# A change to a kernel

A Trainium2 kernel in raw Bass. Each change is traced through the code before it is run; then its result is given, and at the end why.

## The inputs

From the reference program:

~~~python
D_MODEL = 1024
BATCH = 1
SEQ = 256
DEPTH = 1
HEAD_DIM = 64
MIX_WIDTH = D_MODEL
A_WIDTH = MIX_WIDTH // 2
B_WIDTH = MIX_WIDTH - A_WIDTH
A_HEADS = A_WIDTH // HEAD_DIM
B_HEADS = B_WIDTH // (2 * HEAD_DIM)
DIL_PATTERNS = ((128, 1), (512, 4), (2048, 16))
BAND_BLOCK = 128
Q_BLOCK = 128
N_EXPERTS = 32
TOP_K = 4
D_FF = D_MODEL
SWIGLU_LIMIT = 7.0
SWIGLU_ALPHA = 1.702
MOE_BLOCK = 128
RMS_EPS = 1e-6
ATTN_SCALE = HEAD_DIM ** -0.5
IN_SIZES = (A_WIDTH, A_WIDTH, A_WIDTH, B_WIDTH, B_WIDTH, B_WIDTH)
IN_WIDTH = sum(IN_SIZES)
IN_SPLITS = tuple(int(v) for v in np.cumsum(IN_SIZES)[:-1])
DEPTH_2 = 2
GRID_W = 64
CTX_LEN = 256
N_Q_HEADS = 8
N_KV_HEADS = 2
GQA_GROUP = N_Q_HEADS // N_KV_HEADS
HEAD_DIM_2 = 128
ATTN_WIDTH = N_Q_HEADS * HEAD_DIM_2
KV_WIDTH = N_KV_HEADS * HEAD_DIM_2
ROPE_THETA = 10000.0
ROPE_FREQS = HEAD_DIM_2 // 4
ATTN_SCALE_2 = 1.0 / math.sqrt(HEAD_DIM_2)
GMLP_WIDTH = D_MODEL
GMLP_GROUPS = 4
GMLP_GROUP_DIM = GMLP_WIDTH // GMLP_GROUPS
def setup_inputs(seed=0):
    out = dict(first_inputs(seed))
    for name, value in second_inputs(seed + 1).items():
        if name != "x":
            out[name + "_2"] = value
    return out
def setup_inputs(seed=0):
    import zlib
    import numpy as np
    out = dict(_drawn_inputs(seed))
    spreads = {}
    factors = {'norm1_g': 2.817,
     'a_q_norm_g': 8.0,
     'a_k_norm_g': 8.0,
     'b_q_norm_g': 5.135,
     'b_k_norm_g': 4.755,
     'lambda_q1': 8.0,
     'lambda_q2': 2.914,
     'diff_norm_g': 4.555,
     'b_router': 4.59,
     'b_gate_up': 8.0,
     'b_down': 8.0,
     'ctx_2': 3.116,
     'q_norm_g_2': 8.0,
     'k_norm_g_2': 8.0,
     'conv_b_2': 7.909,
     'conv_norm_b_2': 8.0}
    for name, (base, spread) in spreads.items():
        noise = np.random.default_rng([zlib.crc32(name.encode()), seed]).standard_normal(out[name].shape)
        drawn = base * np.exp(spread * noise) if base else spread * noise
        out[name] = jnp.asarray(drawn.astype(out[name].dtype))
    for name, factor in factors.items():
        out[name] = (out[name] * factor).astype(out[name].dtype)
    return out
~~~

## The kernel

This version passes the check below. Parts that the changes do not touch are left out, as marked.

~~~python
from contextlib import ExitStack, contextmanager
import numpy as np
import concourse.bass as bass
from concourse import mybir
F32 = mybir.dt.float32
I32 = mybir.dt.int32
U32 = mybir.dt.uint32
ALU = mybir.AluOpType
ACT = mybir.ActivationFunctionType
AX = mybir.AxisListType.X
P = 128
D = 1024
KD = D // P
SEQ = 256
TT = SEQ // P
# ... lines 16 to 31 left out
MODW = 384
MOD1 = 6 * D // MODW
MODF = MODW // P
EARLY = 6
# ... lines 36 to 84 left out
def _place():
# ... lines 86 to 88 left out
    after = {("cg", 0): [("h", 3)], ("gu", 0): [("turn", 5)], ("qkv", 4): [("turn", 0)], ("qkv", 5): [("turn", 2)],
             ("out", "gmlp", 0): [("sv", 3)], ("out", "attn", 0): [("avg", H2 - 1)], ("out", "conv", 0): [("var",)],
             ("h", 0): [], ("mu",): [("out", "gmlp", 3)], ("var",): [("mu",)], ("bc", 0): [("out", "attn", 3)], ("bc", 1): [("bc", 0)],
             ("wo", 3): [("bc", 1)]}
# ... lines 93 to 102 left out
    place, done, n = {}, {}, 0
# ... lines 104 to 192 left out
    held, before = {}, {}
    for c in range(CH["total"]):
        s = place_of(c)[0]
        before[c] = held.get(s)
# ... lines 197 to 221 left out
CST = {}
def _cst():
    c = 0
    for name, n in (("ident", 128), ("ones", 128), ("tri", 128), ("iota", 2 * CAP), ("iotae", NE), ("index", 1), ("lane", 1), ("fold", 32), ("pairsel", 2), ("cos", 128),
# ... lines 226 to 232 left out
class Signals:
# ... lines 234 to 237 left out
    def sem(self, name):
        if name not in self.sems:
            self.sems[name] = self.ctx.enter_context(self.nc.semaphore(name))
        return self.sems[name]
    def mark(self, name, *keys, inc=1):
        name = self.prefix + name
        self.count[name] = self.count.get(name, 0) + inc
        for key in keys:
            assert (self.prefix, key) not in self.marks, key
            self.marks[self.prefix, key] = (name, self.count[name], self.tag)
        return self.sem(name), inc
    def at(self, key, lag=0):
        found = self.known.get((self.prefix, key)) or self.known.get(("", key))
        if found is None:
            assert not self.known, key
            return self.sem("unknown"), 1
        name, v, tag = found
        step, trips = self.per.get((tag, name), (0, 1))
        if tag is not None and tag == self.tag:
            v -= lag * step
            assert v >= 1, (key, v)
            return self.sem(name), self.i * step + v
        return self.sem(name), v + step * (trips - 1)
    def last(self, name):
        name = self.prefix + name
        if self.tag is None:
            return self.sem(name), self.count[name]
        return self.sem(name), self.i * self.per.get((self.tag, name), (1, 1))[0] + self.count[name]
# ... lines 266 to 278 left out
def build(nc, args, known, per):
    stream, mods_d, mods2_d, cols_d, rows_d, cst_d, x_d, ctx_d, ws_d, wr_d, bd_d, bgu_d, out_d = args
    with ExitStack() as ctx:
        def sb(name, shape, dt=F32):
            return ctx.enter_context(nc.sbuf_tensor(name, shape, dt))
# ... lines 284 to 286 left out
        cst = sb("cst", [P, CST["total"]])
# ... lines 288 to 292 left out
        cond = sb("cond", [P, 24])
# ... lines 294 to 301 left out
        ps = ctx.enter_context(nc.psum_tensor("ps", [P, 8, 512], F32))
# ... lines 303 to 305 left out
        K = Signals(nc, ctx, known, per)
        mark, at, last = K.mark, K.at, K.last
        landed = [K.sem(f"weights_landed{s}") for s in range(RING + 1)]
        inputs_stored = K.sem("input_rows_stored")
        inputs_came = [K.sem(f"input_rows_came{s}") for s in range(2)]
        upper_came = K.sem("upper_input_rows_came")
        gains_stored = K.sem("gain_rows_stored")
        gains_spread = K.sem("gain_rows_spread")
        SPREAD = {(0, 0): 1, (0, 1): 3, (1, 0): 4, (1, 1): 5}
        rows_stored = K.sem("expert_rows_stored")
        rows_came = [K.sem(f"expert_rows_came{s}") for s in range(4)]
        shared_landed = K.sem("shared_modulation_landed")
        spare_landed = [K.sem(f"spare_weights_landed{s}") for s in range(len(SPARE))]
# ... lines 319 to 324 stand in the diff
            ap = area[:, off:off + n]
            if len(shape) == 2:
                ap = ap.rearrange("p (a b) -> p a b", a=shape[0])
            if len(shape) == 3:
                ap = ap.rearrange("p (a b c) -> p a b c", a=shape[0], b=shape[1])
            return ap
        stat_at = {}
        stat_n = [0]
        def stat(key, n=1):
            if isinstance(key, tuple) and key[-1] in ("ms", "rt", "rstd"):
                key = key[:-1] + ("ssq",)
            if key not in stat_at:
                stat_at[key] = stat_n[0]
                stat_n[0] += n
                assert stat_n[0] <= NSTAT, stat_n
            return stats[:, stat_at[key]:stat_at[key] + n]
        def col(name, i=0, n=1):
            return cols[:, COL[name] + i:COL[name] + i + n]
        def con(name, n, off=0):
            return cst[:, CST[name] + off:CST[name] + off + n]
        ident, ones = con("ident", P), con("ones", P)
        B1 = 2048
        xn1 = v(B1, TT, D)
# ... lines 348 to 385 left out
        came = [v(at_, D) for at_ in (25088, 26112, 18880, 19904)]
# ... lines 387 to 398 left out
        selw = v(12800, TT, WIDE)
        extra = v(25088, 4, 512)
        iotaw = v(B1 + 13269, WIDE)
        dgy = v(B1 + 2048, KD, P)
        gate2b = v(B1 + 3072, D)
# ... lines 404 to 409 stand in the diff
            return v(B1 + 14336 if g == EARLY - 1 else MODW * (g % EARLY if g < EARLY else g - EARLY), MODW)
        condb = v(B1 + 4096, KD, 64)
        pairb = [v(B1 + 4608, 512), v(B1 + 7168, 512)] * 2 + [v(29184, 512), v(29696, 512)] * 2
        part2 = v(B1 + 15808, MODC, MODC * P)
        part2t = v(B1 + 16320, 2 * MODC * P)
        folded = rows[:, 0:256].rearrange("p (g r f s) -> p g r f s", g=2, r=4, f=MODG * MODC)
        mods2 = v(25088, KD, MODC * P)
        spare = [v(at_, 4, 512) for at_ in (25088, 27136, 15808, 18880)]
# ... lines 418 to 473 left out
        def tokens_of(l, i, t):
            n = SEQ // 2 if l else SEQ
            at_ = t if l or second(i) else 1 - t
            return slice(n * at_, n * at_ + n)
        def quarter(l, i, t, part):
            if second(i):
                return hid[:, 8 * FF2[i % 4][1] + 4 * part:8 * FF2[i % 4][1] + 4 * part + 4, tokens_of(l, i, t)]
            return hT[:, 4 * part:4 * part + 4, tokens_of(l, i, t)]
# ... lines 482 to 494 left out
        def ends(l, i, t, o):
            if second(i):
                n = 1 if l else TT
                at_ = 512 * FF2[i % 4][0] + 256 * o
                return yb[:, n * t:n * t + n, at_:at_ + 256]
# ... lines 500 to 503 left out
        condv = cond[:, 8:24].rearrange("p (s k) -> p k s", s=2)
        xn1v = v(B1, KD, SEQ)
        spill_landed = [K.sem(f"spill_weights_landed{s}") for s in range(SPILL_RING)]
# ... lines 507 to 523 left out
        def _(pe):
            mm = nc.tensor.matmul
            nxt = {"folds": 0, "acc": 0, "aux": 0, "side": 0, "all": 0}
            banks = {"acc": (0, 1, 2, 3), "aux": (4, 5, 6, 7), "side": (2, 3), "folds": (1,), "all": tuple(range(8))}
            def claim(pool, key):
                if pool == "context":
                    b = 4
                elif pool == "context_second":
                    b = 6
                elif pool == "context_aux":
                    b = 5
                else:
                    b = banks[pool][nxt[pool] % len(banks[pool])]
                    nxt[pool] += 1
                if b in users:
                    pe.wait_ge(*at(("drained", users[b])))
                users[b] = key
                bank_of[key] = b
                return b
            def chunk(c):
                if c > K.asked:
                    pe.wait_ge(*landing_of(c))
                    K.asked = c
# ... lines 547 to 552 left out
            def features(first, kgs, rhs, n, key, j0=0, nb=4, ready=None):
                for j in range(nb):
                    b = claim("acc", (key, j0 + j))
# ... lines 556 to 562 left out
            def tokens(first, kgs, lhs, tiles, key, ready=None, then=None):
                for t in range(tiles):
                    b = claim("acc", (key, t))
                    for k in range(4 * kgs):
                        if ready and t == 0:
                            pe.wait_ge(*at(ready[k]))
                        w = chunk(first + k // 4)
                        i = mm(ps[:, b, :], lhs(k, t), w[:, k % 4, :], start=(k == 0), stop=(k == 4 * kgs - 1))
# ... lines 571 to 576 stand in the diff
                    for j in range(MODF):
                        f = MODF * m + j
                        i = mm(ps[:, b, f:f + 1], part1(g)[:, j * P:(j + 1) * P], ones[:, 0:1], start=True, stop=True)
                i.then_inc(*mark("modulation_full", ("full", key)))
            def turn(src, key, n, ready, first=0):
                b = claim("aux", key)
                for r in ready:
                    pe.wait_ge(*at(r))
# ... lines 585 to 592 stand in the diff
                for t in range(TT):
                    c0 = (0, 512, 1536, 2048)[m]
                    turn(lambda j: proj[:, t, c0 + j * P:c0 + (j + 1) * P], ("qk", m, t), 4, [("qkn", m)])
            for g in range(3):
                tokens(CH["w_in"] + 2 * g, 2, lambda k, t: hT1[:, k, t * P:(t + 1) * P], TT, ("proj", g),
# ... lines 598 to 600 left out
            def later_products():
                for g in range(3, 6):
                    for t in range(TT):
                        key = (("proj", g), t)
                        b = claim("side", key)
# ... lines 606 to 612 left out
            def pair_products():
                for n in range(PAIRG + PAIRL):
                    b = claim("side", ("pair", n))
# ... lines 616 to 629 left out
            def fold_pair(n):
                if n <= PAIRG:
                    b = claim("aux" if n < PAIRG else "folds", ("pairs", n))
# ... lines 633 to 638 left out
                i.then_inc(*mark("modulation_full", ("full", ("pairs", n))))
            def head(key, q, k, hp, lo):
                b = claim("acc", key)
# ... lines 642 to 649 left out
            def weigh(key, vcol, n, between):
                turn(lambda j: sbuf_p[:, key[1] % 2, j * P:(j + 1) * P], ("pt",) + key, 3, [("prob",) + key])
                between()
                b = claim("aux", ("o",) + key)
# ... lines 654 to 660 left out
            banks["acc"] = (0, 1)
# ... lines 662 to 672 left out
            for h in range(B_HEADS + 1):
# ... lines 674 to 678 left out
                if h:
                    weigh(("B", h - 1), 2560 + P * (h - 1), P, lambda: pair_rows(rows_))
                    close_sums(("ada", h), FOLDS[h - 1], claim("aux", ("ada", h)))
# ... lines 682 to 684 left out
            banks["acc"] = (0, 1, 2, 3)
# ... lines 686 to 695 left out
            for k in range(KD):
                turn(lambda t: xn1[:, t, k * P:(k + 1) * P], ("h2", k), TT, ["xn2"])
            b = claim("aux", "logits")
# ... lines 699 to 825 left out
            def expert_chunk(e, ci, wait_it):
# ... lines 827 to 832 left out
                if wait_it:
                    base = 16 * (2 * NE * (K.spill_pass) + ci // SPILL_RING + 1)
                    pe.wait_ge(spill_landed[ci % SPILL_RING], K.i * 32 + base)
# ... lines 836 to 940 left out
            def expert(tag, e, before, scattered, weighed, sums, work):
# ... lines 942 to 973 left out
                if sums and sums_at(e):
# ... lines 975 to 980 left out
                    i.then_inc(*mark("modulation_full", (tag, "sums")))
# ... lines 982 to 996 left out
            def ending(tag, done):
                for t in range(TT):
                    pe.wait_ge(*at((done, "y")))
                    pe.wait_ge(*at((done, "y+", 1) if t == 0 else (("end", tag), "y+", 0)))
# ... lines 1001 to 1037 left out
            for l in range(LAYERS):
# ... lines 1039 to 1124 left out
                def feature_sum(which):
                    b = claim("aux", (L, which))
                    pe.wait_ge(*at((L, "tiles_added", which, KD - 1)))
                    mm(ps[:, b, 0:N], ones, totals_over[which], start=True, stop=True).then_inc(*mark("mixed_full", ("full", (L, which))))
                def later_sums(g, part=None):
                    key = ("sums", g) if part is None else ("sums", g, part)
                    n = MODG * MODC
                    lo, hi = (0, n) if part is None else (n // 2 * part, n // 2 * part + n // 2)
                    b = claim("aux" if part == 0 or g > MODS // MODG else "all", key)
                    pe.wait_ge(*at(("folded_half" if part == 0 else "folded", g)))
# ... lines 1135 to 1137 left out
                    i.then_inc(*mark("modulation_full", ("full", key)))
# ... lines 1139 to 1146 left out
                def parts(c, key, halves, between):
                    bs = [claim("acc", (key, j)) for j in range(4)]
                    for n, (lo, hi) in enumerate(halves):
# ... lines 1150 to 1159 left out
                def mixed(t, g):
                    b = claim("acc", ((L, "wo", g), t))
# ... lines 1162 to 1179 left out
                def product(i, p):
                    n = N if l == 0 else P
                    first, last_ = not second(i) or i % 2 == 0, group(i) == i
                    key = (L, "part", group(i), p)
                    b = claim("all", key) if first else bank_of[key]
# ... lines 1185 to 1231 left out
        def _(dve):
            V = nc.vector
            TS, TT_, STT = V.tensor_scalar, V.tensor_tensor, V.scalar_tensor_tensor
            def B(key):
                return bank_of[key]
            def rstd_of(key, n, width):
# ... lines 1238 to 1253 stand in the diff
                    dve.wait_ge(*last("partial_steps"))
                    STT(acc, w[:, k], cond[:, k:k + 1], acc, ALU.mult, ALU.add).then_inc(*mark("partial_steps", *([("part", g)] if k == KD - 1 else [])))
                    yield
            def whole_sums(g):
                for _ in partial_sums(g):
                    pass
            def take_mod(key, f0, n):
                dve.wait_ge(*at(("full", key)))
                TT_(mod[:, f0:f0 + n], ps[:, B(key), 0:n], col("b_ada", f0, n), ALU.add).then_inc(*mark("vector_steps", ("drained", key)))
                dve.wait_ge(*last("vector_steps"))
# ... lines 1264 to 1273 stand in the diff
            dve.wait_ge(*last("vector_steps"))
            def modulate(name, A, sh):
                for k in range(KD):
                    dve.wait_ge(*at(("full", (name, k))))
# ... lines 1278 to 1304 left out
            def head_norms(m):
                r = rstd_of(("qk", m), 16, HD1)
                for t in range(TT):
                    i = TT_(heads(m, t), heads(m, t), r[:, 8 * t:8 * t + 8].unsqueeze(2).to_broadcast([P, 8, HD1]), ALU.mult)
                i.then_inc(*mark("normed", ("qkn", m)))
# ... lines 1310 to 1325 left out
            for s in range(2):
                V.tensor_copy(condb[:, :, 32 * s:32 * s + 32], cond[:, 8 + 8 * s:16 + 8 * s].unsqueeze(2).to_broadcast([P, KD, 32])).then_inc(*mark("vector_steps", *(["condb"] if s else [])))
# ... lines 1328 to 1349 left out
            for h in range(A_HEADS + 1):
# ... lines 1351 to 1353 left out
                if h < A_HEADS:
# ... lines 1355 to 1361 left out
                    V.reciprocal(stat((("A", h), "rden"), 2), stat((("A", h), "den"), 2)).then_inc(*mark("vector_steps"))
# ... lines 1363 to 1384 left out
                V.tensor_copy(ov, ps[:, B(key), 0:256].rearrange("p (t d) -> p t d", t=TT)).then_inc(*mark("vector_steps", ("drained", key)))
# ... lines 1386 to 1391 left out
            for h in range(B_HEADS + 1):
# ... lines 1393 to 1396 left out
                if h < B_HEADS:
                    for c in range(2):
                        dve.wait_ge(*at(("exp", ("B", h, c))))
                        V.reciprocal(stat(("B", h, c, "rd"), 2), stat((("B", h, c), "den"), 2)).then_inc(*mark("vector_steps"))
# ... lines 1401 to 1426 left out
            i.then_inc(*mark("normed", "oB"))
# ... lines 1428 to 1434 left out
            for t in range(TT):
                for g in range(2):
                    dve.wait_ge(*at(("full", ("mixT", t, g))))
                    xs = x[:, t, 512 * g:512 * g + 512]
                    TT_(xs, xs, ps[:, B(("mixT", t, g)), :], ALU.add).then_inc(*mark("x_updated", ("drained", ("mixT", t, g)), *(["x1"] if t == 1 and g == 1 else [])))
# ... lines 1440 to 1442 left out
            i.then_inc(*mark("normed", "xn2"))
# ... lines 1444 to 1453 left out
                V.tensor_copy(idxf[:, t, :], idx[:, t, :]).then_inc(*mark("vector_steps"))
# ... lines 1455 to 1457 left out
            for t in range(TT):
                dve.wait_ge(*at(("gexp", t)))
                V.reciprocal(stat(("gr", t)), stat(("gsum", t))).then_inc(*mark("vector_steps"))
# ... lines 1461 to 1484 left out
                V.tensor_copy(gate[:, 0:NE, t], gpick[:, t, :]).then_inc(*mark("vector_steps"))
# ... lines 1486 to 1500 left out
                V.tensor_reduce(moved_, temp, AX, ALU.add).then_inc(*mark("vector_steps"))
# ... lines 1502 to 1508 left out
                V.tensor_copy(table[:, LASTB, :], moved_).then_inc(*mark("vector_steps"))
# ... lines 1510 to 1537 left out
                V.tensor_copy(order[:, 0:NE], others).then_inc(*mark("vector_steps"))
# ... lines 1539 to 1554 left out
                V.tensor_copy(iotaw[:, 0:CAP], iot[:, 0:CAP]).then_inc(*mark("vector_steps"))
# ... lines 1556 to 1558 left out
            def normalise(L, norm, t, ready):
# ... lines 1560 to 1562 left out
                TS(dst, src, r, None, ALU.mult).then_inc(*mark("normed", (L, ready, t)))
# ... lines 1564 to 1589 left out
            def modulation_steps(m, w, part2, part2t):
                conds = 2 if m < MODS + MODG else 1
                for k in range(KD):
                    for s in range(conds):
                        c = cond[:, 8 + 8 * s + k:9 + 8 * s + k]
                        acc = part2[:, s]
# ... lines 1596 to 1642 left out
            def context_heavy(step):
                kind, i = step[0], step[-1]
                key = ("C",) + step
                if kind in ("gate", "wo") or step == ("qkv", 1):
                    if step == ("wo", 3):
                        r = rstd_of(("C", "y"), TT, D)
                        dve.wait_ge(*at(("drained", ("C", "bc", 1))))
                        for t in range(TT):
                            STT(yc[:, t, :], yc[:, t, :], r[:, t:t + 1], bcc, ALU.mult, ALU.mult).then_inc(*mark("vector_steps"))
                            dve.wait_ge(*last("vector_steps"))
                            TT_(ctxr[:, t, :], ctxr[:, t, :], yc[:, t, :], ALU.add).then_inc(*mark("x_updated", ("L0", "x1", TT + t)))
# ... lines 1654 to 1665 left out
                if kind in ("gu", "gv"):
# ... lines 1667 to 1675 left out
                    if step == ("gv", 3):
# ... lines 1677 to 1681 left out
                        j.then_inc(*mark("normed", ("C", "gvn")))
                if kind == "qkv":
# ... lines 1684 to 1693 left out
                    TT_(heads_(tqc[:, i % 4]), heads_(tbc), rows[:, g0:g0 + P].unsqueeze(1).to_broadcast([P, 4, P]), ALU.mult).then_inc(*mark("normed", ("drained", key)))
# ... lines 1695 to 1712 left out
            def context_light(step):
# ... lines 1714 to 1732 left out
                if kind == "score":
                    V.tensor_reduce(stat(("C", "nm"), TT), pairs(ps[:, b, :]), AX, ALU.max, negate=True).then_inc(*mark("maxima_ready", ("C", "nm", i)))
                    dve.wait_ge(*at(("drained", key)))
                    V.reciprocal(stat(("C", "rd"), TT), stat(("C", "den"), TT)).then_inc(*mark("vector_steps"))
# ... lines 1737 to 1753 left out
                if kind == "var":
                    TS(rsc, ps[:, b, 0:SEQ], 1.0 / D, EPS, ALU.mult, ALU.add).then_inc(*mark("vector_steps", ("drained", key), ("ms", ("C", "cvn"))))
                    dve.wait_ge(*at(("root", ("C", "cvn"))))
                    V.reciprocal(rsc, rsc).then_inc(*mark("vector_steps"))
# ... lines 1758 to 1782 left out
                V.tensor_reduce(at_slot, at_row, AX, ALU.add).then_inc(*mark("vector_steps"))
# ... lines 1784 to 1911 left out
            V.tensor_reduce(onehot[:, 0:NE], ident.rearrange("p (r e) -> p e r", e=NE), AX, ALU.add).then_inc(*mark("vector_steps"))
# ... lines 1913 to 1952 left out
            V.tensor_copy(stat("done"), flag[:, 0:1]).then_inc(*mark("x_updated", *[("x2", t) for t in range(TT)]))
            def coefficients(l, parts):
                dve.wait_ge(*last("modulation_read"))
                for part in parts:
# ... lines 1957 to 1961 left out
                    for s in range(conds):
                        for scale, gain, at_ in ((8, "mix_pre", 0), (32, "ffn_pre", 2)):
                            if f0 <= scale < f1:
                                STT(aff[:, at_ + s], modb[:, s, scale:scale + 8], 1.0, col((gain, l), 0, 8), ALU.add, ALU.mult).then_inc(*mark("vector_steps"))
                                dve.wait_ge(*last("vector_steps"))
                        for gate_, gain, at_ in ((16, "mix_post", 4), (40, "ffn_post", 6)):
                            if f0 <= gate_ < f1:
                                TT_(aff[:, at_ + s], modb[:, s, gate_:gate_ + 8], col((gain, l), 0, 8), ALU.mult).then_inc(*mark("vector_steps", ("gain", l, at_ // 2 - 2, s)))
# ... lines 1970 to 1979 left out
            for l in range(LAYERS):
# ... lines 1981 to 2059 left out
                i.then_inc(*mark("normed", (L, "gvn")))
# ... lines 2061 to 2090 left out
                def head_norm(g, t):
# ... lines 2092 to 2115 left out
                    if t >= TT:
                        TT_(hv(dst), hv(qn), gb, ALU.mult).then_inc(*mark("normed", ready))
                    else:
# ... lines 2119 to 2129 left out
                        TT_(dst, dst, scr[:, 3, 0:w_], ALU.add).then_inc(*mark("normed", ready))
                    dve.wait_ge(*last("normed"))
# ... lines 2132 to 2141 left out
                for n in range(len(units)):
                    if n < len(units):
# ... lines 2144 to 2149 left out
                        for t in range(TT):
                            dve.wait_ge(*at(("drained", (key, "s", t))))
                            V.reciprocal(stat(("rden", t)), stat(("den", n % 2, t))).then_inc(*mark("vector_steps"))
# ... lines 2153 to 2186 left out
                V.reciprocal(scr[:, 1, 0:N], scr[:, 1, 0:N]).then_inc(*mark("vector_steps"))
                dve.wait_ge(*last("vector_steps"))
                for k in range(KD):
                    TT_(cv[:, k, 0:N], cv[:, k, 0:N], scr[:, 1, 0:N], ALU.mult).then_inc(*mark("vector_steps"))
                    dve.wait_ge(*last("vector_steps"))
                    TS(cv[:, k, 0:N], cv[:, k, 0:N], col(("conv_g", l), k), col(("conv_nb", l), k), ALU.mult, ALU.add).then_inc(*mark("normed", (L, "cvz", k)))
# ... lines 2193 to 2270 left out
                def taken(i, p):
                    dve.wait_ge(*at((L, "made", i, p)))
                    return like(l, i, ps[:, B((L, "part", i, p)), :])
# ... lines 2274 to 2276 left out
                def free(i, p):
                    return "drained", (L, "part", i, p)
                def sum_of(i):
                    return like(l, i, partial[GROUPS.index(i) % 2])
                def onto(i, t, o, part, *keys, op=ALU.add):
                    dst = ends(l, i, t, o)
                    if second(i) and i > 8:
                        plus(dst, dst, part, *keys[:1], op=op)
                        plus(dst, dst, sum_of(i), *keys[1:])
                    else:
                        plus(dst, sum_of(i), part, *keys, op=op)
                def combine_first(i):
                    part = taken(i, 2)
                    dve.wait_ge(*at((L, "first", i)))
                    onto(i, 0, 0, part, free(i, 2), (L, "ended", i, 0, 0))
# ... lines 2292 to 2346 left out
        def _(act):
# ... lines 2348 to 2351 left out
            for dst, src, name in ((cols[:, 0:head], cols_d[:, 0:head], "cols"), (x[:, :, :], x_d, "x"),
                                   (cst[:, 0:tri], cst_d[:, 0:tri], "cst")):
                act.dma_start(dst, src).then_inc(*mark("load_" + name, name, inc=16))
            def sumsq(key, tiles, junk, ready=()):
                for r in ready:
                    act.wait_ge(*at(r))
                for t, src in enumerate(tiles):
# ... lines 2359 to 2361 left out
                root(key, len(tiles))
            def root(key, n):
                act.wait_ge(*at(("ms", key)))
                A(stat((key, "rt"), n), stat((key, "ms"), n), ACT.Sqrt).then_inc(*mark("roots_ready", ("root", key)))
            act.wait_ge(*at("cols"))
# ... lines 2367 to 2372 stand in the diff
                                   (wr[:, :, :], wr_d, "wr"), (bdn[0:NE, :], bd_d, "bdn"), (ws[:, :, :, :], ws_d, "ws")):
                act.dma_start(dst, src).then_inc(*mark("load_" + name, name, inc=16))
            act.wait_ge(*at("ldot"))
            A(stat("lexp", 2), stat("ldot", 2), ACT.Exp).then_inc(*mark("exps_ready", "lexp"))
            def copied(g, t):
                act.wait_ge(*at(("full", (("proj", g), t))))
                A(proj[:, t, 512 * g:512 * g + 512], ps[:, B((("proj", g), t)), :], ACT.Identity).then_inc(*mark("products_copied", ("drained", (("proj", g), t))))
# ... lines 2380 to 2385 left out
            def turned_prob(n):
# ... lines 2387 to 2390 left out
                A(sbuf_pt[:, key[1] % 2], ps[:, B(("pt",) + key), 0:384], ACT.Identity).then_inc(*mark("turned_copied", ("drained", ("pt",) + key)))
# ... lines 2392 to 2405 left out
            for h in range(B_HEADS):
# ... lines 2407 to 2419 left out
                A(pairb[h], ps[:, B(("pair", h)), :], ACT.Identity).then_inc(*mark("products_copied", ("drained", ("pair", h))))
            turned_prob(A_HEADS + B_HEADS - 1)
            root("oB", 8)
            act.wait_ge(*at(("full", ("ada", B_HEADS))))
            act.dma_start(ctxr[:, :, :], ctx_d).then_inc(*mark("load_ctx", "ctx", inc=16))
            sumsq("x2", [x[:, t, :] for t in range(TT)], junk1b, ["x1"])
            def pair_sums(n):
                act.wait_ge(*at(("full", ("pair", n))))
                act.wait_ge(*at(("full", ("pairs", n - 2)) if n > PAIRG + 1 else ("part", MOD1 - 1)))
                A(pairb[n], ps[:, B(("pair", n)), :], ACT.Identity).then_inc(*mark("products_copied", ("drained", ("pair", n))))
# ... lines 2430 to 2433 left out
            act.wait_ge(*at("x1"))
            for n in range(4):
                act.dma_start(bgu[NE * n:NE * n + NE, :], bgu_d[:, 512 * n:512 * n + 512]).then_inc(*mark("load_bgu", *(["bgu"] if n == 3 else []), inc=16))
            for t in range(TT):
                for g in range(2):
                    act.wait_ge(*at(("full", ("h2t", t, g))))
                    A(xn1[:, t, 512 * g:512 * g + 512], ps[:, B(("h2t", t, g)), :], ACT.Identity).then_inc(*mark("turned_copied", ("drained", ("h2t", t, g))))
                    act.wait_ge(*last("turned_copied"))
                    act.dma_start(rows_h[SEQ * g + P * t:SEQ * g + P * t + P, :], xn1[:, t, 512 * g:512 * g + 512]).then_inc(inputs_stored, 16)
            for n in range(PAIRG + 1, PAIRG + PAIRL):
                pair_sums(n)
            def totals_begin(t):
                for g in range(2):
                    act.wait_ge(*at(("full", ("bias", t, g))))
                    A(yacc[:, t, 512 * g:512 * g + 512], ps[:, B(("bias", t, g)), :], ACT.Identity).then_inc(*mark("products_copied", ("drained", ("bias", t, g))))
# ... lines 2449 to 2454 left out
            def context_heavy(step):
# ... lines 2456 to 2466 left out
                if kind in ("gu", "gv"):
                    A(tbc, ps[:, b, :], ACT.Square).then_inc(*mark("squares_ready", ("sq", key)))
                    act.wait_ge(*at(("cub", key)))
                    A(tbc, tbc, ACT.Sigmoid, scale=GELU_C).then_inc(*mark("sigmoids", ("gs", key)))
# ... lines 2471 to 2479 left out
                if step == ("qkv", 1):
                    A(vb[:, TT:2 * TT, :], pairs(ps[:, b, :]), ACT.Identity).then_inc(*mark("values_ready", ("drained", key)))
# ... lines 2482 to 2486 left out
                if kind == "wo":
                    A(yc[:, :, SEQ * i:SEQ * i + SEQ], pairs(ps[:, b, :]), ACT.Identity).then_inc(*mark("products_copied", ("drained", key)))
# ... lines 2489 to 2491 left out
            def context_light(step):
# ... lines 2493 to 2519 left out
                if kind == "turn":
                    dst = kT[:, :, SEQ:2 * SEQ] if i == 0 else qTc[:, 2 * (i - 2):2 * (i - 2) + 2, :]
                    A(dst, pairs(ps[:, b, :]), ACT.Identity).then_inc(*mark("turned_copied", ("drained", key)))
                if kind == "prob":
                    A(ptc, pairs(ps[:, b, :]), ACT.Identity).then_inc(*mark("turned_copied", ("drained", key)))
                if kind == "avg":
                    A(qTc[:, i, :], ps[:, b, 0:SEQ], ACT.Identity).then_inc(*mark("heads_read", ("drained", key)))
                if kind == "bc":
                    A(bcc[:, 512 * i:512 * i + 512], ps[:, b, :], ACT.Identity).then_inc(*mark("spread_copied", ("drained", key)))
# ... lines 2529 to 2540 left out
            def rows_in(tag, n=0):
                if n < 2:
                    act.wait_ge(*at((tag, "rows")))
                    A(xes[n], ps[:, 2, :], ACT.Identity).then_inc(*mark("rows_copied", (tag, "xe")))
# ... lines 2545 to 2550 left out
                A(xT, ps[:, 3, :].rearrange("p (c q) -> p c q", c=4), ACT.Identity).then_inc(*mark("inputs_ready", (tag, "xT")))
            def wide_block(tag, work):
                for h in range(2):
                    act.wait_ge(*at((tag, "g", h)))
                    A(sgw[h], gbw[h], ACT.Sigmoid, scale=ALPHA).then_inc(*mark("sigmoids", (tag, "sig", h)))
# ... lines 2556 to 2562 left out
                A(selgT, ps[:, 2, 0:SEQ], ACT.Identity).then_inc(*mark("selection_ready", (tag, "selgT")))
# ... lines 2564 to 2571 left out
            def expert(tag, weighed, store, work):
                act.wait_ge(*at((tag, "g")))
                A(sg, gb, ACT.Sigmoid, scale=ALPHA).then_inc(*mark("sigmoids", (tag, "sig")))
# ... lines 2575 to 2577 left out
                if weighed:
                    act.wait_ge(*at((tag, "selT")))
                    A(selgT, ps[:, 2, 0:SEQ], ACT.Identity).then_inc(*mark("selection_ready", (tag, "selgT")))
                act.wait_ge(*at((tag, "aTr")))
                A(actT, ps[:, 0, :].rearrange("p (c q) -> p c q", c=4), ACT.Identity).then_inc(*mark("hidden_copied", (tag, "actT")))
# ... lines 2583 to 2587 left out
                A(ysb, ps[:, 7 if store else 1, :], ACT.Identity).then_inc(*mark("outputs_ready", (tag, "y")))
# ... lines 2589 to 2601 left out
            with nc.scalar.If(over > 0):
                K.prefix = "spill_"
                for p in range(1, NPASS):
                    tag = f"moe{p}"
                    A(stat(("primer", tag)), stat(("x1", "rt"), TT)[:, 0:1], ACT.Identity).then_inc(*mark("outputs_ready"))
# ... lines 2607 to 2610 left out
            for l in range(LAYERS):
# ... lines 2612 to 2618 left out
                if l == 0:
# ... lines 2620 to 2624 left out
                    act.wait_ge(*at(("L0", "x1", 2 * TT - 1)))
# ... lines 2626 to 2638 left out
                for n in range(len(items) + 1):
# ... lines 2640 to 2644 left out
                    if n:
                        key, dst, w_ = items[n - 1]
                        act.wait_ge(*at(("cub", key)))
                        A(tmp[:, (n - 1) % 4, 0:w_], tmp[:, (n - 1) % 4, 0:w_], ACT.Sigmoid, scale=GELU_C).then_inc(*mark("sigmoids", ("gs", key)))
# ... lines 2649 to 2662 left out
                for g in range(3):
                    for t in range(nh if g == 2 else nt):
# ... lines 2665 to 2668 left out
                        if g == 2:
                            A(vb[:, t, :], ps[:, B(key), 256:512], ACT.Identity).then_inc(*mark("values_ready", ("vcopied", key)))
                        root(key, 4 if g < 2 else 2)
                    for t in range(nt if g else 0):
                        act.wait_ge(*at(("full", (L, "q", g - 1, t))))
                        A(uT[:, 4 * g - 4:4 * g, t * P:(t + 1) * P],
                               ps[:, B((L, "q", g - 1, t)), :].rearrange("p (h q) -> p h q", h=4), ACT.Identity).then_inc(*mark("turned_copied", ("drained", (L, "q", g - 1, t))))
                units = units_of[l]
                for n in range(len(units) + 2):
# ... lines 2678 to 2687 left out
                    if 1 <= n <= len(units):
# ... lines 2689 to 2691 left out
                        for t in range(TT):
# ... lines 2693 to 2695 left out
                            A(ptb[(n - 1) % 2][:, 0:nk, t * P:(t + 1) * P],
                                   ps[:, B((key, "pt", t)), 0:nk * P].rearrange("p (j q) -> p j q", j=nk), ACT.Identity).then_inc(*mark("turned_copied", ("drained", (key, "pt", t))))
                    if n >= 2:
# ... lines 2699 to 2701 left out
                        A(uT[:, h, seg * SEQ:(seg + 1) * SEQ], ps[:, B((key, "o")), 0:SEQ], ACT.Identity).then_inc(*mark("heads_read", ("drained", (key, "o"))))
# ... lines 2703 to 2716 left out
                for t in range(nt):
                    for g in range(2):
                        key = ((L, "wo", g), t)
                        act.wait_ge(*at(("full", key)))
                        A(yb[:, t, 512 * g:512 * g + 512], ps[:, B(key), :], ACT.Identity).then_inc(*mark("products_copied", ("drained", key)))
# ... lines 2722 to 2735 left out
                for n, i in enumerate(GROUPS):
# ... lines 2737 to 2739 left out
                    A(like(l, i, partial[n % 2]), like(l, i, ps[:, B((L, "part", i, 1)), :]), ACT.Identity).then_inc(
                        *mark("products_copied", ("drained", (L, "part", i, 1)), (L, "first", i)))
# ... lines 2742 to 2745 left out
                for part in range(2):
                    tiles = range(nf // 2 * part, nf // 2 * part + nf // 2)
                    for o in range(2):
                        act.wait_ge(*at((L, "ended", FFU - 1, part, o)))
# ... lines 2750 to 2759 left out
        def _(pool):
            pool.wait_ge(*at("x1"))
            pool.wait_ge(*at(("part", MOD1 - 1)))
            for n, (e, ci) in enumerate(SPARE):
# ... lines 2764 to 2785 left out
            for l in range(LAYERS):
# ... lines 2787 to 2839 left out
                for t in range(TT):
                    pool.wait_ge(*at((L, "x1", t)))
                spread_gains(1)
        @block.sync
        def _(sp):
            used = K.sem("weights_used")
            def load(c, slot_, sem):
                sp.dma_start(ring[:, slot_], stream[c].rearrange("p (k n) -> p k n", k=4)).then_inc(sem, 16)
            def one(c, d):
                if c == EXTRA_FIRST:
                    sp.wait_ge(*at((("moe", 0), "chunk", 8)))
                if EARLIER[c] is not None:
# ... lines 2852 to 2859 stand in the diff
                load_mod(g)
            for c in range(CH["moe"]):
                one(c, c)
                for g in {6: (6, 7), 7: (8,), 8: (9, 10), 9: (11,), 10: (12,), 11: (13,), 12: (14,), 13: (15,)}.get(c, ()):
                    load_mod(g)
            sp.wait_ge(*at(("part", MOD1 - 1)))
# ... lines 2866 to 2869 left out
            for e in range(NBLK):
                if e == 1:
                    sp.wait_ge(*at("flag"))
# ... lines 2873 to 2884 left out
            with nc.sync.If(over > 0):
                sp.wait_ge(used, CH["after_moe"])
                again = K.sem("spill_weights_used")
                for ci in range(CPE):
                    if ci >= SPILL_RING:
                        sp.wait_ge(again, ci - SPILL_RING + 1)
                    load(DRAM["moe"] + ci, ci % SPILL_RING, spill_landed[ci % SPILL_RING])
                for p in range(NPASS - 1):
                    with sp.Fori(0 if p else 1, NE) as e:
                        for ci in range(CPE):
                            sp.wait_ge(again, e * CPE + (CPE * NE * p + ci - SPILL_RING + 1))
                            load(e * CPE + (DRAM["moe"] + ci), ci % SPILL_RING, spill_landed[ci % SPILL_RING])
                sp.wait_ge(again, CPE * NE * (NPASS - 1))
# ... lines 2898 to 2903 left out
            with sp.Fori(nxt_c // RING, full_) as r:
                for s in range(RING):
                    sp.wait_ge(used, r * RING + (s - RING + 1))
# ... lines 2907 to 2909 left out
            for name in ("ws", "wr", "bdn", "bgu", "ctx"):
                sp.wait_ge(*at(name))
            for t in range(TT):
                sp.wait_ge(*at(("L1", "x2", t)))
                sp.dma_start(out_d[:, t, :], x[:, t, :]).then_inc(*mark("stored", ("out", t), inc=16))
            sp.wait_ge(K.sem("stored"), 16 * TT)
    return K
def _constants():
# ... lines 2918 to 2920 left out
    c[:, CST["ones"]:CST["ones"] + P] = 1
# ... lines 2922 to 2940 left out
        at = P * t
# ... lines 2942 to 2948 left out
def kernel(**inputs):
# ... lines 2950 to 2955 left out
        at = DRAM[name]
# ... lines 2957 to 2959 left out
    mods = wide(a["w_ada"][0], MODW)
# ... lines 2961 to 2966 left out
        at = DRAM["moe"] + CPE * e
# ... lines 2968 to 2989 left out
    for step in HEAVY:
        kind, i = step[0], step[-1]
        if kind == "cg":
            part = np.concatenate([w[:, 3584 + P * i:3584 + P * i + P], w[:, 4608 + P * i:4608 + P * i + P]], 1)
        elif kind == "out":
            part = out_of[step[1]][1][:, SEQ * i:SEQ * i + SEQ]
        elif kind == "wo":
            part = a["w_out_2"][0][:, SEQ * i:SEQ * i + SEQ]
        else:
            off = {"gu": 1536 + SEQ * i, "gv": 2560 + SEQ * i, "qkv": (1024, 1280, 0, 256, 512, 768)[i % 6],
                   "gate": 5632 + out_of.get(step[1], (0,))[0] + SEQ * i}[kind]
            part = w[:, off:off + SEQ]
# ... lines 3002 to 3037 left out
    def program(known, per):
        nc = bacc.Bacc("TRN2", target_bir_lowering=False, num_devices=1, dynamic_dma_scratch_size=SCRATCH)
        args = [nc.dram_tensor(n, w.shape, F32, kind="ExternalInput").ap() for n, w in arrays.items()]
        args.append(nc.dram_tensor("out", (P, TT, D), F32, kind="ExternalOutput").ap())
# ... lines 3042 to 3046 left out
~~~

## The check

Each version is built for the chip and then run in the instruction-level simulator with its race detector on. The run must end, and the outputs must be finite and agree with the reference within bounds. A version can fail by a data race, a semaphore race, a deadlock, NaN or inf, wrong values, a read of memory that it has not written, or a refusal by the build. The simulator fills memory that was never written with NaN and refuses most reads of bytes that still belong to an earlier tile.

## Change 1, to the kernel above

~~~diff
--- before.py
+++ after.py
@@ -319,6 +319,7 @@
         later_landed = [K.sem(f"later_modulation_landed{s}") for s in range(2)]
         middle_landed = [K.sem(f"middle_modulation_landed{s}") for s in range(2)]
         mods_landed = [K.sem(f"modulation_weights_landed{s}") for s in range(2)]
+        early_landed = [K.sem(f"early_modulation_weights_landed{g}") for g in range(EARLY)]
         def v(off, *shape):
             n = int(np.prod(shape))
             assert off + n <= AREA, (off, n)
@@ -404,6 +405,9 @@
         wr = v(23808, KD, NE)
         bdn = v(24064, D)
         mods = v(25088, 2, KD * MODW)
+        early = [v(at_, KD, MODW) for at_ in (25088, 28160, 6144, 9216, 12288, 18432)]
+        def by_vector(g):
+            return MODF if g >= EARLY or g == EARLY - 2 else MODF - 1
         def sums_at(e):
             return [m // MODG for m, at_ in enumerate(MOD_AT) if at_ is not None and at_ in ((e - 1, 1), (e, 0)) and m % MODG == MODG - 1]
         def part1(g):
@@ -571,6 +575,24 @@
                         closed(i, (key, t), first + k // 4, t == tiles - 1 and k % 4 == 3, k == 4 * kgs - 1)
                     if then:
                         then(t)
+            def early_columns(b):
+                pe.wait_ge(*at("cond"))
+                for m, g in enumerate([*range(EARLY - 2), EARLY - 1, EARLY - 2]):
+                    if by_vector(g) < MODF:
+                        pe.wait_ge(early_landed[g], 16)
+                        for j in range(by_vector(g), MODF):
+                            f = MODF * g + j
+                            for k in range(KD):
+                                i = mm(ps[:, b, f:f + 1], early[g][:, k, j * P:(j + 1) * P], cond[:, k:k + 1], start=(k == 0), stop=(k == KD - 1))
+                    if g == 1:
+                        pe.wait_ge(*at("cst"))
+                    done = [g - 1] if 0 < g < EARLY - 2 else [EARLY - 3] if g == EARLY - 1 else [EARLY - 2, EARLY - 1] if g == EARLY - 2 else []
+                    for d in done:
+                        pe.wait_ge(*at(("part", d)))
+                        for j in range(by_vector(d)):
+                            f = MODF * d + j
+                            i = mm(ps[:, b, f:f + 1], part1(d)[:, j * P:(j + 1) * P], ones[:, 0:1], start=True, stop=True)
+                i.then_inc(*mark("modulation_full", ("full", "ada")))
             def close_sums(key, chunks, b):
                 for m, g in enumerate(chunks):
                     pe.wait_ge(*at(("part", g)))
@@ -585,8 +607,7 @@
                 for j in range(first, n):
                     i = nc.tensor.transpose(ps[:, b, j * P:(j + 1) * P], src(j), ident)
                 i.then_inc(*mark("turned", ("full", key)))
-            pe.wait_ge(*at("cst"))
-            close_sums("ada", range(EARLY), claim("aux", "ada"))
+            early_columns(claim("aux", "ada"))
             for k in range(KD):
                 turn(lambda t: xn1[:, t, k * P:(k + 1) * P], ("h1", k), TT, ["xn1"])
             def turned_heads(m):
@@ -1238,16 +1259,20 @@
                 dve.wait_ge(*at(("ssq", key)))
                 TS(stat((key, "ms"), n), stat((key, "ssq"), n), 1.0 / width, EPS, ALU.mult, ALU.add).then_inc(*mark("means_ready", ("ms", key)))
                 dve.wait_ge(*at(("root", key)))
-                V.reciprocal(stat((key, "rstd"), n), stat((key, "rt"), n)).then_inc(*mark("vector_steps"))
+                V.reciprocal(stat((key, "rstd"), n), stat((key, "rt"), n)).then_inc(*mark("vector_steps", *(["x1_rstd"] if key == "x1" else [])))
                 dve.wait_ge(*last("vector_steps"))
                 return stat((key, "rstd"), n)
             dve.wait_ge(*at("cols"))
             dve.wait_ge(*at("cond_sig"))
             TT_(cond[:, :], cond[:, :], col("cond", 0, 24), ALU.mult).then_inc(*mark("cond_ready", "cond"))
             def partial_sums(g):
-                dve.wait_ge(mods_landed[g % 2], 16 * (g // 2 + 1))
-                w = mods[:, g % 2].rearrange("p (k n) -> p k n", k=KD)
-                acc = part1(g)
+                if g < EARLY:
+                    dve.wait_ge(early_landed[g], 16)
+                    w = early[g][:, :, 0:by_vector(g) * P]
+                else:
+                    dve.wait_ge(mods_landed[g % 2], 16 * ((g - EARLY) // 2 + 1))
+                    w = mods[:, g % 2].rearrange("p (k n) -> p k n", k=KD)
+                acc = part1(g)[:, 0:by_vector(g) * P]
                 TS(acc, w[:, 0], cond[:, 0:1], None, ALU.mult).then_inc(*mark("partial_steps"))
                 yield
                 for k in range(1, KD):
@@ -1264,10 +1289,7 @@
             dve.wait_ge(*last("cond_ready"))
             for g in range(EARLY):
                 if g == 2:
-                    r = rstd_of("x1", TT, D)
-                    for t in range(TT):
-                        i = TS(xn1[:, t, :], x[:, t, :], r[:, t:t + 1], None, ALU.mult)
-                    i.then_inc(*mark("normed", "xn1"))
+                    rstd_of("x1", TT, D)
                 whole_sums(g)
             take_mod("ada", 0, EARLY * MODF)
             STT(aff[:, 0], mod[:, 8:16], 1.0, col("norm1", 0, 8), ALU.add, ALU.mult).then_inc(*mark("vector_steps"))
@@ -2367,6 +2389,10 @@
             A(cond[:, :], col("cond", 0, 24), ACT.Sigmoid).then_inc(*mark("sigmoids", "cond_sig"))
             act.wait_ge(*at("x"))
             sumsq("x1", [x[:, t, :] for t in range(TT)], junk1b)
+            act.wait_ge(*at("x1_rstd"))
+            for t in range(TT):
+                i = A(xn1[:, t, :], x[:, t, :], ACT.Identity, scale=stat(("x1", "rstd"), TT)[:, t:t + 1])
+            i.then_inc(*mark("first_normed", "xn1"))
             act.wait_ge(*at(("part", EARLY - 1)))
             for dst, src, name in ((rows[:, :], rows_d.partition_broadcast(P), "rows"),
                                    (cst[:, tri:], cst_d[:, tri:], "tables"), (cols[:, head:], cols_d[:, head:], "more_cols"),
@@ -2852,8 +2878,10 @@
                     sp.wait_ge(used, EARLIER[c] + 1)
                 sp.dma_start(kept_at(c), stream[d].rearrange("p (k n) -> p k n", k=4)).then_inc(landing_of(c)[0], 16)
             def load_mod(g):
-                if g >= 2:
-                    sp.wait_ge(*at(("part", g - 2)))
+                if g < EARLY:
+                    sp.dma_start(early[g], mods_d[g].rearrange("p (k n) -> p k n", k=KD)).then_inc(early_landed[g], 16)
+                    return
+                sp.wait_ge(*at(("full", "ada") if g < EARLY + 2 else ("part", g - 2)))
                 sp.dma_start(mods[:, g % 2], mods_d[g]).then_inc(mods_landed[g % 2], 16)
             end, cut = CH["total"], CH["after_moe"]
             for g in range(EARLY):
~~~

### Trace

**Step 1. Hunks in order.**
- Adds six semaphores `early_landed[g]`.
- Adds `early`, six views of 8*384 = 3072 words each in `area`, and `by_vector(g)`.
- Adds `early_columns(b)` on PE. It replaces the `cst` wait and `close_sums("ada", ...)`, and uses the first `aux` bank, 4.
- `rstd_of` gains the key `x1_rstd` on `vector_steps`.
- `partial_sums` reads `early[g]` for g < 6, narrowed by `by_vector`, and renumbers the `mods_landed` waits.
- The DVE write of `xn1` goes away. ACT writes it instead, on a new semaphore `first_normed`.
- `load_mod` sends g < 6 to `early` without a wait. Chunks 6 and 7 wait for `("full", "ada")`.

**Step 2. Space of the six views.** They cover 25088–28160, 28160–31232, 6144–9216, 9216–12288, 12288–15360 and 18432–21504. None overlaps another. The top, 31232, equals the top of `mods` (25088 + 6144), so `v`'s assert against `AREA` holds. `part1(0..4)` covers 0–1920, `part1(5)` covers 16384–16768 and `xn1` covers 2048–4096. None of them meets a view.

**Step 3. Does every early column get written once?** `by_vector` is 2 for g = 0, 1, 2, 3, 5 and 3 for g = 4. The PE order is 0, 1, 2, 3, 5, 4.
- g=0: column f = 2 from eight matmuls; `done` is empty.
- g=1: f = 5, then the wait on `cst`, then `done=[0]` gives f = 0, 1.
- g=2: f = 8, `done=[1]` gives 3, 4.
- g=3: f = 11, `done=[2]` gives 6, 7.
- g=5: f = 17, `done=[3]` gives 9, 10.
- g=4: no direct column, `done=[4, 5]` gives 12, 13, 14 and 15, 16.

All of 0..17 are filled, which is what `take_mod("ada", 0, 18)` reads. `ones` is first read after `pe.wait_ge(*at("cst"))`.

**Step 4. Accumulation in bank 4.** Each direct column opens with `start=(k == 0)` and closes at k = 7 before another column starts. The Trainium skill's PSUM page says `first_mm` clears bits over the bank and not the data, so a later start cannot harm a finished column. No two groups are open together. The operands are [128,128] and [128,1] in fp32 SBUF, legal for PE. The sum over k and partitions equals what the DVE partials folded with `ones` give. The values agree.

**Step 5. Who writes what PE reads?** `early[g]` is written by the SP DMA; PE waits `early_landed[g] >= 16`, the full count of the only DMA on that semaphore. `cond` is written in place by DVE; PE waits `at("cond")` first. `part1(d)` is guarded by `("part", d)`, marked at k = 7. DVE completed the first 256 words for two-column chunks, and PE reads only `range(by_vector(d))`, so no unwritten third column is touched.

**Step 6. DVE loop.** For g=0, `w` is [P, 8, 256] and `acc` is [P, 256], matching. For g=4 both are 384 wide. For g=6, slot 0 waits 16*((6-6)//2+1) = 16; g=7, slot 1, 16; g=8, slot 0, 32; g=15, slot 1, 16*(9//2+1) = 80. Slot 1 receives 7, 9, 11, 13, 15, which is five loads and 80. The counts agree.

**Step 7. Reuse of `mods`.** Load 6 overwrites `early[0]`, load 7 `early[1]`. Could PE or DVE still read them? Both loads wait for `("full", "ada")`, put on PE's last matmul, which itself waited for parts 4 and 5. DVE finished parts in order, and PE matmuls complete in order. Load 8 waits for part 6, the previous reader of slot 0. DVE's write of `part1(6)` at 0–384 follows `take_mod`, which waited for the same mark. That closes both.

**Step 8. Writers into the other views.** `condb` at 6144 and `pairb` at 6656 and 9216 come after `take_mod` or after later PE products. The ACT loads wait only for part 5, while PE may still be reading the third column of `early[5]`. Of their printed targets, `wr` (23808–24064) and `bdn` (24064–25088) lie outside every view. The places of `ws`, `rows` and `junk1b` stand in lines left out. `junk1b` matters, since ACT squares into it while the early DMAs land; its address cannot be told here. The w_in chunks go through `kept_at`, also unprinted; the extra slot at 25088 is held back by the wait at `EXTRA_FIRST`.

**Step 9. The move of `xn1` to ACT.** `stat` maps `ssq`, `ms`, `rt` and `rstd` to one slot. DVE's reciprocal marks `x1_rstd` and ACT waits for it, so the scale pointer is fresh. The mark key is made once, for key `"x1"` only, so the uniqueness assert holds. Is the semaphore shared with DVE's `normed`? A shared name would number ACT's mark after all of DVE's. The line reads `mark("first_normed", "xn1")`, a name only ACT increments, so the wait is for 1. `turn(..., ["xn1"])` looks the key up under that name. An increment on the second activation covers the first, ACT being strict FIFO. Its [P,1] scale operand is a form the ScalarE page allows. Even if `junk1b` overlapped `xn1`, the chain ssq, ms, root, `x1_rstd` orders them.

**Step 10. Later writes of `x` and `xn1`.** DVE updates `x` after `("full", ("mixT", ...))`, which descends from PE's read of `xn1`, hence from ACT's read of `x`. The `xn2` rewrite follows the same chain. The removed DVE block took only the `normed` mark with it.

**Step 11. Cycles.** DVE at g=2 waits for ACT's root; ACT's root waits for `ms`, which DVE issues just before. ACT then waits for the reciprocal, issued once that root is there, without any further need of ACT. SP issues all early loads unblocked and stalls at chunk 6 for `ada`, which needs the early loads, `cond`, `cst` (first ACT loads) and DVE parts. PE needs nothing from chunk 6 before `ada`. No cycle forms.

**Step 12. Semaphores.** Seven more are created; the total cannot be formed from the printed lines.

**Step 13. Weighing.** No printed line yields a fault. The riskiest new access is the refill of 25088–31232 while PE reads the early weights, closed by `sp.wait_ge(*at(("full", "ada") if g < EARLY + 2 else ...))`. What remains is an unseen buffer such as `junk1b` or `ws` lying in a view, which would be a data race. The gaps left around `xn1` and `part1(5)` suggest chosen free space. The forecast is a pass.

Verdict before the run: it passes the check (chance of passing: 83 in 100).

### Result

The version passed the check.

## Why change 1 passed

A near version deadlocked:

~~~text
DeadlockException: Deadlock detected!
simulate(): machine quiescent with 41 timeline(s) still parked — deadlock:
  core 0 I-10151: parked on SemWait { wait: SyncWait { sync_type: semaphore, id: 147, ant_name: Some("turned"), wait_mode: sem_ge_imm, wait_value: Some(1), wait_reg: None }, receive_overhead_ns: 7 }
  core 0 I-119: parked on SemWait { wait: SyncWait { sync_type: semaphore, id: 146, ant_name: Some("normed"), wait_mode: sem_ge_imm, wait_value: Some(63), wait_reg: None }, receive_overhead_ns: 29 }
[cut]
~~~

From that version to this one:

~~~diff
--- before.py
+++ after.py
@@ -2393,5 +2393,5 @@
             for t in range(TT):
                 i = A(xn1[:, t, :], x[:, t, :], ACT.Identity, scale=stat(("x1", "rstd"), TT)[:, t:t + 1])
-            i.then_inc(*mark("normed", "xn1"))
+            i.then_inc(*mark("first_normed", "xn1"))
             act.wait_ge(*at(("part", EARLY - 1)))
             for dst, src, name in ((rows[:, :], rows_d.partition_broadcast(P), "rows"),
~~~

The place most easily broken is the move of the `xn1` write from DVE to ACT. `mark` numbers a semaphore's increments in the order in which the code is traced. The DVE block is traced before the ACT block, yet `xn1` is needed near the start of the run, by `turn(..., ("h1", k), TT, ["xn1"])`. The line that keeps it right is `i.then_inc(*mark("first_normed", "xn1"))`. No other printed line uses that name, so PE waits for the value 1.

The near version differs only in writing `mark("normed", "xn1")` there. The message shows a wait for `normed` at 63. That fits 62 DVE marks numbered first, though left-out lines prevent a full recount. I-119 is likely PE's wait for `xn1`. I-10151, parked on `turned` at 1, is likely DVE waiting in `modulate` for the first `("full", ("h1", k))`. Without that turn DVE does not reach its later `normed` marks, such as `qkn`, `oB` and `xn2`, so 63 never comes.

The rule, that a mark's value counts all marks traced before it under that name, comes from the code of `Signals.mark`. The message confirms the result.

On a chip. No chip run of this version is shown, and a pass in the simulator leaves that open.

The trace in hindsight. Step 9 decided it: it asked whether the semaphore was shared with DVE's `normed`, said that a shared name would number ACT's mark after all of DVE's, and closed this with `mark("first_normed", "xn1")`. The near run shows exactly that failure.

Step 13 ranked the refill of `mods` as riskiest, while the near failure lay in step 9's line. Step 8 rested on left-out lines for `junk1b`, `ws`, `rows` and `kept_at`, and step 12 for the semaphore total. The pass settles both for the simulator. Step 13's remark on "chosen free space" was a guess.

To carry over. When a producer moves to another engine and semaphore values are counted in trace order, check that its mark does not share a name with marks of an engine traced earlier whose later increments depend on the moved one.
